# A change to a kernel

A Trainium2 kernel in raw Bass. Each change is traced through the code before it is run; then its result is given, and at the end why.

## The inputs

From the reference program:

~~~python
D_MODEL = 1024
BATCH = 1
SEQ = 256
DEPTH = 2
CHUNK = 64
EPS = 1e-6
GM_WIDTH = 1024
GM_GROUPS = 4
GM_BLOCK = 128
MLA_HEADS = 8
MLA_NOPE = 128
MLA_ROPE = 64
MLA_VDIM = 128
MLA_QK_DIM = MLA_NOPE + MLA_ROPE
MLA_Q_RANK = 384
MLA_KV_RANK = 256
MLA_WIDTH = MLA_HEADS * MLA_VDIM
ROPE_THETA = 10000.0
Q_BLOCK = 128
LRU_WIDTH = 1280
LRU_BLOCKS = 16
LRU_BW = LRU_WIDTH // LRU_BLOCKS
LRU_C = 8.0
CONV_W = 4
IN_SIZES = (GM_WIDTH, GM_WIDTH, GM_WIDTH, MLA_Q_RANK, MLA_KV_RANK, MLA_ROPE, MLA_WIDTH,
            LRU_WIDTH, LRU_WIDTH, D_MODEL, D_MODEL, D_MODEL)
N_IN = sum(IN_SIZES)
N_A = DEPTH // 2
N_B = DEPTH - N_A
POOL_WINDOWS = (2, 4, 8, 16)
POOL_GROUP = D_MODEL // len(POOL_WINDOWS)
N_HEADS = 16
HEAD_DIM = 64
N_KV_GROUPS = 4
HEADS_PER_GROUP = N_HEADS // N_KV_GROUPS
CMP_STRIDE = 16
CMP_LEN = 2 * CMP_STRIDE
CMP_HIDDEN = 128
SLC_BLOCK = 64
N_SELECT = 16
WINDOW = 512
Q_BLOCK_2 = 64
N_BRANCH = 3
ROPE_THETA_2 = 500000.0
ROT_DIM = HEAD_DIM // 4
D_FF = 2816
def setup_inputs(seed=0):
    out = dict(first_inputs(seed))
    for name, value in second_inputs(seed + 1).items():
        if name != "x":
            out[name + "_2"] = value
    return out
def setup_inputs(seed=0):
    import zlib
    import numpy as np
    out = dict(_drawn_inputs(seed))
    spreads = {}
    factors = {'gm_ln_g': 4.464,
     'gm_ln_b': 4.127,
     'gm_bs': 3.979,
     'mla_q_norm_g': 8.0,
     'mla_kv_norm_g': 8.0,
     'lru_b_a': 42.332,
     'lru_b_x': 24.612,
     'norm_kv_2': 8.0,
     'cmp_pos_k_2': 8.0,
     'cmp_pos_v_2': 4.129,
     'ffn_conv_b_2': 4.882,
     'norm_ple_2': 8.0}
    for name, (base, spread) in spreads.items():
        noise = np.random.default_rng([zlib.crc32(name.encode()), seed]).standard_normal(out[name].shape)
        drawn = base * np.exp(spread * noise) if base else spread * noise
        out[name] = __import__('jax').numpy.asarray(drawn.astype(out[name].dtype))
    for name, factor in factors.items():
        out[name] = (out[name] * factor).astype(out[name].dtype)
    return out
~~~

## The kernel

This version passes the check below. Parts that the changes do not touch are left out, as marked.

~~~python
import math
from collections import defaultdict
from contextlib import ExitStack
import numpy as np
import concourse.bass as bass
from concourse import mybir
F32 = mybir.dt.float32
F32R = mybir.dt.float32r
I32 = mybir.dt.int32
ACT = mybir.ActivationFunctionType
ALU = mybir.AluOpType
AX = mybir.AxisListType
P = 128
D = 1024
TOK = 256
TT = TOK // P
KT = D // P
L = 2
EPS = 1e-6
GM = 1024
GM_GROUPS = 4
QR, KVR, ROPE, NOPE, VD, HEADS = 384, 256, 64, 128, 128, 8
QKD = NOPE + ROPE
LRU = 1280
LT = LRU // P
# ... lines 26 to 38 left out
SW = 256
PIECE = 1024
RING = 6
SHIFT = 16
FF = 2816
FT = FF // P
# ... lines 45 to 68 left out
def weight_slots():
    out = []
    for l in range(L):
# ... lines 72 to 75 left out
    for l in range(L):
        out += [(8, 256)] * FT + ([(2, 512)] + [(4, 512)] * 5) * 2 + [(4, 512)] * 4
# ... lines 78 to 80 left out
SLOTS = STEPS = weight_slots()
# ... lines 82 to 85 left out
def place(slot):
    k, n = SLOTS[slot]
    return SHIFT if k in (3, 8) else 0
def halves(k):
    return (0, (k + 1) // 2), ((k + 1) // 2, k)
# ... lines 91 to 97 stand in the diff
NCONST = _at
def shape_constants():
    c = np.zeros((P, NCONST), np.float32)
    def put(name, value):
        c[:, CONST[name][0]:CONST[name][1]] = value
    put("ident", np.eye(P))
    put("ones", 1.0)
    s = np.zeros((P, P))
# ... lines 106 to 108 left out
    put("swap1", s)
    s = np.zeros((P, P))
# ... lines 111 to 113 left out
    put("swap2", s)
    inv = (np.float32(10000.0) ** (-np.arange(0, 64, 2, dtype=np.float32) / np.float32(64))).astype(np.float32)
    ang = (np.arange(TOK, dtype=np.float32)[None, :] * inv[:, None]).astype(np.float32)
    put("cos1", np.tile(np.cos(ang), (4, 1)))
    put("sin1", np.concatenate([-np.sin(ang), np.sin(ang)] * 2))
    q = np.arange(P)[:, None]
# ... lines 120 to 126 stand in the diff
    put("cmo1", np.where(e <= q + P, 0.0, -1e30))
    put("cmo0", np.where(e <= q, 0.0, -1e30))
    put("eps", EPS)
    d = np.arange(P) % 64
    inv2 = (np.float32(500000.0) ** (-np.arange(0, 16, 2, dtype=np.float32) / np.float32(16))).astype(np.float32)
    f = np.zeros((P, 4), np.float32)
    f[:, 0] = np.where(d < 16, inv2[d % 8], 0.0)
    f[:, 1] = np.where(d < 8, -1.0, np.where(d < 16, 1.0, 0.0))
    put("freq", f)
    t = np.arange(TOK)
    pools = []
    for win in (2, 4, 8, 16):
        a = ((t[:, None] <= t[None, :]) & (t[:, None] > t[None, :] - win)) / np.minimum(t[None, :] + 1, win)
        a = (a - np.eye(TOK)).astype(np.float32)
        pools += [a[0:P, 0:TOK], a[P:TOK, P:TOK]]
    return np.concatenate([c] + pools, axis=1)
LAYER_ROWS = (("pre", KT), ("qn", 3), ("kvn", 2), ("cw", CONV1 * LT), ("cb", LT),
              ("ba", LT), ("bx", LT), ("lam", LT))
ROW = {}
# ... lines 146 to 172 left out
    def bank(self, ring, j=0):
# ... lines 174 to 178 left out
def program(nc, slots, ins, out):
    ctx = ExitStack()
    with ctx:
        def sb(name, shape, dt=F32):
            return ctx.enter_context(nc.sbuf_tensor(name, shape, dt))
        def overlay(*plans):
# ... lines 185 to 188 left out
                        t = scope.enter_context(nc.sbuf_tensor(name or f"pad{number}_{len(made)}", shape, dt))
                        made[name or f"pad{number}_{len(made)}"] = t
# ... lines 191 to 196 stand in the diff
        cell = sb("cell", [P, 1])
        sink = sb("sink", [P, 8])
        decay = sb("decay", [P, L, LT])
        dt1 = sb("dt1", [P, 4, L, LT])
# ... lines 201 to 208 stand in the diff
        raw = [landing[f"raw{b}"] for b in range(RING)]
        w_lo = [sb(f"w_lo{b}", [P, PIECE + SHIFT], F32R) for b in range(RING)]
        hf = sb("hf", [P, 2, TOK])
        o = overlay(
            [("R", [P, LT, TOK], F32), ("I", [P, LT, TOK], F32),
             ("cqv", [P, 5, TOK], F32), ("c_hi", [P, 5, TOK], F32R), ("c_lo", [P, 5, TOK], F32R),
# ... lines 215 to 236 stand in the diff
             ("pb", [P, 2], F32), ("kcz", [P, 2, NG, 16], F32), ("posi", [P, TOK], I32), ("kcd", [P, 64], F32)],
            [kb(17), ("ident_r", [P, P], F32R), ("causal_r", [P, P], F32R), ("rtmp", [P, 2, TOK], F32),
             ("om", [P, 2, TT, 256], F32), ("otmp", [P, 2, 256], F32), ("Tc", [P, TT, NH, 16], F32)],
            [kb(28), ("q2", [P, KT, TOK], F32), ("kr2", [P, 4, TOK], F32), ("kz", [P, 2, 4, 2, TOK], F32),
             ("h2_hi", [P, KT, TOK], F32R), ("h2_lo", [P, KT, TOK], F32R), ("gtT", [P, TOK], F32), ("tcT", [P, NG, TOK], F32),
             kb(1), ("w1", [P, 2, 16, P], F32), ("cc", [P, 2 * NG + 1, TOK], F32), ("w2", [P, 2, P], F32), ("ge", [P, 4, 60], F32),
             ("ang", [P, 4, TOK], F32), ("vcz", [P, NG, 256], F32)],
            [kb(56), ("t1T", [P, 4, 4, P], F32), ("t0T", [P, 4, 2, P], F32)],
            [kb(78), ("T1", [P, 2, 4, 2, TOK], F32), ("T0", [P, 2, 4, 2, P], F32)],
            [kb(103), (None, [P, 496], F32), ("TcP", [P, TT, NH, 32], F32)],
        )
        ps = [ctx.enter_context(nc.psum_tensor(f"bank{b}", [P, 512], F32)) for b in range(8)]
        sems = {n: ctx.enter_context(nc.semaphore(n)) for n in (
            [f"raw_full{b}" for b in range(RING)] + ["hi_done", "w_split", "w_begun"]
            + [f"full{b}" for b in range(8)] + [f"free{b}" for b in range(8)]
            + ["const_in", "const_first", "x_in0", "x_in1", "post_in", "final_in", "rows_zero", "rows_in", "rows_first", "rows_pool", "par_ready", "x_part", "sq_part",
# ... lines 253 to 257 left out
               "tanh_ready", "gates_ready", "sqrt_ask", "sqrt_done", "m_f", "m_ready", "gate_ready", "decay_part",
# ... lines 259 to 261 left out
               "o_split", "final_ready", "nsa_zero", "masks_r", "h2_ready", "t_max", "tc_ready", "tc_exp", "tc_done", "o_ready", "pool_in", "pos_set", "ht_hi", "ht_ready"])}
# ... lines 263 to 265 left out
        q, qr, kn, vm, kr, krz, xc, zc = o["q"], o["qr"], o["kn"], o["vm"], o["kr"], o["krz"], o["xc"], o["zc"]
        S1, S0, p0T, p1T, zb, yb_hi, yb_lo = (o[k] for k in ("S1", "S0", "p0T", "p1T", "zb", "yb_hi", "yb_lo"))
        vT, lng, lnb, uz, yc_hi, yc_lo = (o[k] for k in ("vT", "lng", "lnb", "uz", "yc_hi", "yc_lo"))
        rec = o["rec"]
        G, ya_hi, ya_lo, ws, wsT, bs = (o[k] for k in ("G", "ya_hi", "ya_lo", "ws", "wsT", "bs"))
# ... lines 271 to 276 left out
        p_in, pf, p_hi, p_lo, pool_a, pt = (o[k] for k in ("p_in", "pf", "p_hi", "p_lo", "pool_a", "pt"))
        y2_hi, y2_lo, ua, ug, sg = (o[k] for k in ("y2_hi", "y2_lo", "ua", "ug", "sg"))
# ... lines 279 to 283 left out
        ident_r, causal_r, h2_hi, h2_lo, gtT = (o[k] for k in ("ident_r", "causal_r", "h2_hi", "h2_lo", "gtT"))
# ... lines 285 to 288 left out
        def piece_of(slot, half):
            piece = 2 * slot + half
            k0, k1 = halves(SLOTS[slot][0])[half]
            return piece, piece % RING, (k1 - k0) * SLOTS[slot][1]
        def weights(t, slot, b, size=PIECE):
            first = place(slot) if b % 2 == 0 else SHIFT - place(slot)
            return t[b][:, first:first + size]
# ... lines 296 to 298 left out
        def _(sp):
# ... lines 300 to 404 left out
            for t in range(TT):
                for half in range(2):
                    cols = slice(half * 512, (half + 1) * 512)
                    sp.wait_ge(sems["out_ready"], 2 * t + half + 1)
                    sp.dma_start(out[0, t * P:(t + 1) * P, cols], m_t[:, t, cols]).then_inc(sems["stored"], 16)
# ... lines 410 to 424 left out
        def _(pool):
# ... lines 426 to 477 left out
            pool.wait_ge(sems["yc_ready"], LT * L)
# ... lines 479 to 493 left out
            pool.wait_ge(sems["f_ready"], 2 + FT)
# ... lines 495 to 500 left out
            pool.wait_ge(sems["sq_part"], 4 + 8 * L + 16)
            pool.dma_start(final_b[:, :], ins["norm_final_2"].partition_broadcast(P)).then_inc(sems["final_in"], 16)
        @block.tensor
        def _(pe):
# ... lines 505 to 511 left out
            def three(out_, lh, ll, rh, rl, start, stop, begins=False):
                first = pe.matmul(out_, lh, rh, start=start, stop=False)
                if begins:
                    begun(first)
                pe.matmul(out_, lh, rl, start=False, stop=False)
                return pe.matmul(out_, ll, rh, start=False, stop=stop)
            def plain(c0, width=P):
                return lambda t, k, n: t[:, k * n + c0:k * n + c0 + width]
            def features(j, job, cols, act, k0=0, start=True, stop=True, ready=None, tiles=KT,
                         only=(0, 1), last_use=True, width=P):
# ... lines 522 to 524 left out
                banks = [w.bank("J", job + t) for t in range(len(cols))]
# ... lines 526 to 530 left out
                for half, k, ka in parts:
                    if k == ka:
                        b = half_ready(slot, half)
                    if ready:
                        pe.wait_ge(sems[ready], w.value(ready, k0 + k + 1 - tiles))
                    for t, col in enumerate(cols):
# ... lines 537 to 540 left out
                        if k == parts[-1][1] and stop:
                            mm.then_inc(sems[f"full{banks[t]}"], 1)
            def queries(j, job):
                slot = w.n["S"] + j
                for half, n in ((0, 2), (1, 1)):
                    banks = [w.bank("J", job + 2 * half + t) for t in range(n)]
# ... lines 547 to 556 left out
            def tokens(j, job, act, k0=0, start=True, stop=True, ready=None, tiles=KT, only=(0, 1)):
                slot = w.n["S"] + j
                k_tiles, n = SLOTS[slot]
                banks = [w.bank("J", job + t) for t in range(TT)]
                if start and 0 in only:
                    for t, bank in enumerate(banks):
                        pe.wait_ge(free[bank], w.turn("J", job + t))
                for half in only:
                    ka, kb = halves(k_tiles)[half]
                    b = half_ready(slot, half)
                    for k in range(ka, kb):
                        if ready:
                            pe.wait_ge(sems[ready], w.value(ready, k0 + k + 1 - tiles))
                        for t in range(TT):
                            hi, lo = (a[:, k0 + k, t * P:(t + 1) * P] for a in act)
                            cols = slice((k - ka) * n, (k - ka + 1) * n)
                            mm = three(ps[banks[t]][:, 0:n], hi, lo, weights(w_hi, slot, b)[:, cols], weights(w_lo, slot, b)[:, cols],
                                       start and k == 0, stop and k == k_tiles - 1, k == ka and t == 0)
                            if stop and k == k_tiles - 1:
                                mm.then_inc(sems[f"full{banks[t]}"], 1)
            def tokens_in_turn(parts, job, act, between=None):
                for t in range(TT):
                    bank = w.bank("J", job + t)
                    if parts[0][1] == 0:
                        pe.wait_ge(free[bank], w.turn("J", job + t))
                    for j, k0 in parts:
                        if between and (t, j) == (1, parts[1][0]):
                            between()
                        slot = w.n["S"] + j
                        k_tiles, n = SLOTS[slot]
                        for half, (ka, kb) in enumerate(halves(k_tiles)):
                            b = half_ready(slot, half)
                            first_piece = (j, half) == (parts[0][0], 0)
                            for k in range(ka, kb):
                                hi, lo = (a[:, k0 + k, t * P:(t + 1) * P] for a in act)
                                cols = slice((k - ka) * n, (k - ka + 1) * n)
                                mm = three(ps[bank][:, 0:n], hi, lo, weights(w_hi, slot, b)[:, cols], weights(w_lo, slot, b)[:, cols],
                                           k0 + k == 0, (j, k) == (parts[-1][0], k_tiles - 1),
                                           k == ka and first_piece == (t == 0))
                    mm.then_inc(sems[f"full{bank}"], 1)
# ... lines 597 to 643 left out
            def keys_values(j, job, act):
                slot = w.n["S"] + j
                bs_ = [half_ready(slot, half) for half in range(2)]
                hi, lo = ([weights(t, slot, b).rearrange("p (h n) -> p h n", h=4) for b in bs_] for t in (w_hi, w_lo))
                for t in range(4):
                    bank = w.bank("J", job + t)
                    pe.wait_ge(free[bank], w.turn("J", job + t))
                    for k in range(2):
                        mm = three(acc(bank), hi[k][:, t, 0:NOPE], lo[k][:, t, 0:NOPE],
                                   act[0][:, k, :], act[1][:, k, :], k == 0, k == 1)
                    mm.then_inc(sems[f"full{bank}"], 1)
                for t in range(TT):
                    bank = w.bank("J", job + 4 + t)
                    pe.wait_ge(free[bank], w.turn("J", job + 4 + t))
                    for k in range(2):
# ... lines 659 to 665 stand in the diff
            pe.wait_ge(sems["rows_first"], 16 * len(FIRST_ACT))
            pe.wait_ge(sems["rows_pool"], 16 * len(FIRST_POOL))
            transposes([rows[:, 0, :]])
            for l in range(L):
                turn_x(between=16 if l else 0)
                for i in range(5):
                    features(0, 0, TWO, h, ready="h_ready")
# ... lines 673 to 690 left out
                pe.wait_ge(sems["conv_ready"], w.taken("conv_ready", LT))
                pe.wait_ge(sems["gate_in"], w.taken("gate_in", 16 * 2 * len(gate_pieces())))
                for t in range(LT):
# ... lines 694 to 776 left out
                def half_wide(act, between=None):
                    for k in range(2):
                        tokens(k, 0, act, k0=4 * k, start=k == 0, stop=k == 1)
# ... lines 780 to 782 left out
                def spatial(tiles):
                    for t in tiles:
                        b = side()
                        for n in range(TT):
                            mm = pe.matmul(ps[b][:, n * P:(n + 1) * P], vT[:, n, t * P:(t + 1) * P],
                                           wsT[:, t * GM_GROUPS // KT, :], start=True, stop=True)
# ... lines 789 to 795 left out
                wide_square("a", (ya_hi, ya_lo), "y_ready")
                wide_square("gb", h)
                wide_square("b", (yb_hi, yb_lo))
                pe.drain().then_inc(sems["b_used"], w.given("b_used"))
                wide_square("gc", h)
                w.go("yc_ready", LT)
# ... lines 802 to 806 left out
                for n in range(2):
                    for j, (k, tiles) in enumerate(PROJ_C):
                        if n == 1 and j == 2:
                            turn_merged(0)
                        tokens(j, 2 * n, (yc_hi, yc_lo), k0=k, start=j == 0, stop=j == 2,
                               ready=None if n else "yc_ready", tiles=LT)
# ... lines 813 to 828 stand in the diff
                pe.wait_ge(sems["p_ready2"], l + 1)
                bs_ = [half_ready(w.n["S"], half) for half in range(2)]
                for u, (n, t) in enumerate(QUARTERS):
                    bank = w.bank("J", u)
                    pe.wait_ge(free[bank], w.turn("J", u))
                    for k in range(2):
                        hi, lo = (a[:, 2 * l + k, t * P:(t + 1) * P] for a in (p_hi, p_lo))
                        cols = slice(n * 512, (n + 1) * 512)
                        mm = three(ps[bank][:, :], hi, lo, weights(w_hi, w.n["S"], bs_[k])[:, cols], weights(w_lo, w.n["S"], bs_[k])[:, cols],
# ... lines 838 to 841 left out
            for t in range(TT):
                pe.wait_ge(sems["x_part"], 4 * (L - 1) + 2 * t + 2)
                turn_token(t, x)
            turned_all()
            def pooled(g):
# ... lines 847 to 849 left out
                for t in range(TT):
                    for k in range(2):
                        pe.wait_ge(sems["h_ready"], w.value("h_ready", 2 * g + k + 1 - KT))
                        slot = w.n["S"]
                        cols = slice((2 * (g % 2) + k) * SW, (2 * (g % 2) + k + 1) * SW)
                        tok = slice(t * P, (t + 1) * P)
                        mm = three(ps[bank][:, t * SW:(t + 1) * SW], h_hi[:, 2 * g + k, tok], h_lo[:, 2 * g + k, tok],
                                   weights(w_hi, slot, b)[:, cols], weights(w_lo, slot, b)[:, cols], k == 0, k == 1, g % 2 == 0 and t == 0 and k == 0)
# ... lines 858 to 885 left out
            def gate_by_token():
                at = w.n["ht_ready"]
                banks = [w.bank("J", t) for t in range(TT)]
                def piece(half, t):
                    slot = w.n["S"]
                    b = half_ready(slot, half)
                    ka, kb = halves(SLOTS[slot][0])[half]
                    if half == 0:
                        pe.wait_ge(free[banks[t]], w.turn("J", t))
# ... lines 895 to 901 stand in the diff
                turn_tile(1)
                piece(1, 0)
# ... lines 904 to 912 stand in the diff
                    ple_product(1)
                turn_x()
                for i in range(FT // 2):
                    features(0, 0, TWO, h, ready="h_ready")
                    features(1, 2, TWO, h)
                    w.go("S", 2), w.go("J", 4)
                w.go("f_ready", FT)
                for n in range(2):
                    for j, (k, tiles) in enumerate(DOWN[:4] if n else DOWN):
                        tokens(j, 2 * n, (y2_hi, y2_lo), k0=k, start=j == 0, stop=j == 5,
                               ready=None if n else "f_ready", tiles=FT)
                    if n:
                        tokens_in_turn([(4, DOWN[4][0]), (5, DOWN[5][0])], 2, (y2_hi, y2_lo), first_tile)
# ... lines 926 to 929 left out
            k0 = w.n["K"]
            def job(name):
                assert w.n["K"] == k0 + NSA_AT[name], name
# ... lines 933 to 1046 left out
            def project2(groups, order, turn=None):
                for g in groups:
                    pe.wait_ge(sems["o_split"], g + 1)
                    for half in range(2):
# ... lines 1051 to 1053 left out
                        for at, (n, t) in enumerate(order):
                            u = QUARTERS.index((n, t))
                            bank = w.bank("J", u)
                            if k == 0:
# ... lines 1058 to 1064 stand in the diff
            query(0)
            b = job("gates")
            pe.wait_ge(free[gate_job % 4], gate_job // 4 + 2)
# ... lines 1068 to 1077 left out
            pe.wait_ge(sems["masks_r"], 1)
# ... lines 1079 to 1123 left out
        def _(act):
            w = Walk(act, "act")
            def hi(j, half, ahead=2):
                slot = w.n["S"] + j + ahead
                if slot < len(SLOTS):
                    piece, b, size = piece_of(slot, half)
                    act.wait_ge(sems[f"raw_full{b}"], landed(piece))
                    act.copy(weights(w_hi, slot, b, size), weights(raw, slot, b, size)).then_inc(sems["hi_done"], 1)
# ... lines 1132 to 1158 left out
            def root(t):
                act.wait_ge(sems["sq_part"], w.value("sq_part"))
                act.wait_ge(sems["sq_bias"], w.taken("sq_bias"))
                act.activation(st[:, 6 + t:7 + t], st[:, 2 * t + 1:2 * t + 2], ACT.Sqrt, bias=st[:, 4 + t:5 + t],
                               scale=1.0 / D).then_inc(sems["root"], w.given("root"))
            def split_h(gain, keep=None):
                for k in range(KT):
# ... lines 1166 to 1170 left out
                    act.activation(h_hi[:, k, :], ps[b][:, (k // 4) * TOK:(k // 4 + 1) * TOK], ACT.Identity, scale=gain(k))\
                        .then_inc(sems["h_hi_done"], w.given("h_hi_done"))
                w.go("h_ready", KT)
                if keep:
                    keep()
                    act.wait_ge(sems["h_ready"], w.value("h_ready"))
                    for k in range(4):
                        act.activation(m[:, k:k + 5:4, :], ps[w.bank("K", k)][:, :].rearrange("p (a n) -> p a n", a=2),
                                       ACT.Identity).then_inc(free[w.bank("K", k)], 1)
# ... lines 1180 to 1182 left out
            def split_token(t, gain):
                for k in range(KT):
                    b = w.bank("K", k % 2)
                    if k < 2:
                        act.wait_ge(full[b], w.turn("K", k))
# ... lines 1188 to 1194 stand in the diff
            act.wait_ge(sems["rows_zero"], 1)
            for name, n in FIRST_ACT:
                act.dma_start(rows[ROW[name]:ROW[name] + n, 0, :], layer_rows(0, name)).then_inc(sems["rows_first"], 16)
# ... lines 1198 to 1213 left out
            def high_yc(i, tile0):
                t = dyn(i, 1, tile0)
                act.wait_ge(sems["yc_f"], w.taken("yc_f"))
                act.copy(yc_hi[:, t, :], R[:, t, :]).then_inc(sems["yc_hi_done"], w.given("yc_hi_done"))
            for l in range(L):
# ... lines 1219 to 1221 left out
                for i in range(5):
# ... lines 1223 to 1227 left out
                    for n in range(2):
                        hi(0, n)
                        first_of("J", n, xc[:, dyn(i, 2, n), :], ACT.Identity,
                                 bias=par[:, bass.ds(l * P + (i * 2 + (ROW["cb"] + n)), 1)],
                                 scale=par[:, bass.ds(l * P + (i * 2 + (ROW["cw"] + 3 * LT + n)), 1)])
# ... lines 1233 to 1252 left out
                for t in range(LT):
# ... lines 1254 to 1259 left out
                    if t == 4:
                        for k in range(5):
                            act.wait_ge(sems["cq_f"], w.taken("cq_f"))
                            act.copy(c_hi[:, k, :], cqv[:, k, :]).then_inc(sems["c_hi_done"], w.given("c_hi_done"))
# ... lines 1264 to 1269 left out
                    act.activation(R[:, t, :], R[:, t, :], ACT.Tanh,
                                          scale=decay[:, bass.ds(l, 1), t])\
# ... lines 1272 to 1310 left out
                def y_tile(k, t, hi_part):
                    act.wait_ge(free[w.bank("K", k)], w.turn("K", k) + 1)
                    act.copy(hi_part[:, t, :], hf[:, t % 2, :]).then_inc(sems["y_hi_done"], w.given("y_hi_done"))
# ... lines 1314 to 1351 left out
                def high_ya():
                    for t in range(KT):
                        act.wait_ge(sems["y_f"], w.taken("y_f"))
                        act.copy(ya_hi[:, t, :], hf[:, t % 2, :]).then_inc(sems["y_hi_done"], w.given("y_hi_done"))
# ... lines 1356 to 1378 left out
                def high_merged(n):
                    for u in range(2):
# ... lines 1381 to 1387 stand in the diff
                    for j in range(1, 5):
                        act.wait_ge(free[w.bank("J", -j)], w.turn("J", -j) + 1)
# ... lines 1390 to 1405 left out
                for n in range(2):
                    if n == 0:
                        high_merged(1)
                        if l == L - 1:
                            for j in range(L):
                                act.wait_ge(sems["pf_ready"], w.taken("pf_ready"))
                                for f in range(2):
                                    ins_ = act.copy(p_hi[:, 2 * j + f, :], pf[:, 2 * j + f, :])
# ... lines 1414 to 1443 left out
            def ffn(l):
# ... lines 1445 to 1451 left out
                for i in range(FT // 2):
                    for s, (dst, c0) in enumerate(((ua, 0), (ug, FT))):
                        for n in range(2):
                            if s == n == 0:
                                act.wait_ge(sems["f_ready"], w.taken("f_ready", 2))
                            first_of("J", 2 * s + n, dst[:, n, :], ACT.Identity,
                                     bias=col(i * 2 + (conv_row(l, 3) + c0 + n)),
                                     scale=col(i * 2 + (conv_row(l, 2) + c0 + n)))
# ... lines 1460 to 1486 left out
                for n in range(2):
# ... lines 1488 to 1493 left out
                    for t in range(TT):
                        if n == 0:
                            act.wait_ge(sems["inverse"], w.value("root", t - 1))
                        evac("J", 2 * n + t, G_t[:, t, n * 512:(n + 1) * 512], ACT.Sigmoid, width=512,
                             scale=st[:, 10 + t:11 + t])
# ... lines 1499 to 1508 left out
            k0 = w.n["K"]
            def at(name):
                return NSA_AT[name] - (w.n["K"] - k0)
            def second_slot():
# ... lines 1513 to 1519 stand in the diff
                        .then_inc(sems["h_hi_done"], w.given("h_hi_done"))
            for j in range(6):
# ... lines 1522 to 1526 left out
                for n in range(2):
# ... lines 1528 to 1530 left out
                    if j < 2:
                        for g_ in range(2):
                            src = ps[b][64 * g_:64 * g_ + 64, 0:TOK]
                            act.activation(cc[0:64, 5 * j + 2 * n + g_, :], src, ACT.Identity)
                            ins_ = act.activation(cc[64:P, 5 * j + 2 * n + g_, 0:TOK - 1], src[:, 1:TOK], ACT.Identity)
# ... lines 1536 to 1544 left out
                if j == 3:
                    act.wait_ge(sems["gelu_ask"], w.taken("gelu_ask"))
                    act.activation(ge[:, 2:4, :], ge[:, 2:4, :], ACT.Tanh, scale=math.sqrt(2 / math.pi))\
# ... lines 1548 to 1557 left out
            for n in range(4):
                ins_ = act.activation(vcz[32 * n:32 * n + NCMP, :, HD * n:HD * n + HD],
                                      ps[b][0:NCMP, 0:256].rearrange("p (g d) -> p g d", g=NG), ACT.Identity)
# ... lines 1561 to 1563 left out
            def query(i):
                for n in range(2):
                    if i < 2:
                        hi(i, n)
                    evac("J", 2 * i + n, q2[:, 2 * i + n, :], scale=SCALE2)
# ... lines 1569 to 1582 left out
                    evac("K", at(f"X{g}.{n}"), t1T[:, n, :, :].rearrange("p b n -> p (b n)"), width=512)
                evac("K", at(f"X{g}.5"), t0T[:, 2:4, :, :].rearrange("p a b n -> p (a b n)"), width=512)
            def high_o(g):
# ... lines 1586 to 1592 stand in the diff
            preload(ACT.Exp)
            exps2(0)
            exps2(1)
# ... lines 1596 to 1624 left out
        def _(dve):
            w = Walk(dve, "dve")
            def lo(j, half, ahead=2):
                slot = w.n["S"] + j + ahead
                if slot < len(SLOTS):
                    piece, b, size = piece_of(slot, half)
                    dve.wait_ge(sems["hi_done"], piece + 1)
                    dve.tensor_tensor(weights(w_lo, slot, b, size), weights(raw, slot, b, size), weights(w_hi, slot, b, size).bitcast(F32),
                                      ALU.subtract).then_inc(sems["w_split"], 1)
# ... lines 1634 to 1641 left out
            def scaled_x(t):
                inverse(t)
                for half in range(2):
                    cols = slice(half * 512, (half + 1) * 512)
                    dve.tensor_scalar(G_t[:, t, cols], x[:, t, cols], st[:, 8 + t:9 + t], None, ALU.mult)\
# ... lines 1647 to 1651 left out
            def low_h(gain, keep=False, between=None):
                for k in range(KT):
# ... lines 1654 to 1657 left out
                    dve.scalar_tensor_tensor(h_lo[:, k, :], ps[b][:, (k // 4) * TOK:(k // 4 + 1) * TOK], gain(k),
                                             h_hi[:, k, :].bitcast(F32), ALU.mult, ALU.subtract)\
# ... lines 1660 to 1664 left out
                w.go("K", KT // 2)
            def low_token(t, gain):
                for k in range(KT):
# ... lines 1668 to 1674 stand in the diff
                    dve.sem_inc(free[w.bank("K", k)], 1)
                w.go("K", 2)
            def add_x_bank(n, t, u):
# ... lines 1678 to 1699 left out
            def decay_input():
                lam = par[:, 0:2 * P].rearrange("p (l n) -> p l n", l=2)[:, :, ROW["lam"]:ROW["lam"] + LT]
# ... lines 1702 to 1719 left out
            def begin(t):
# ... lines 1721 to 1726 left out
                dve.reciprocal(rec[:, :, :], rec[:, :, :]).then_inc(sems["dve_step"], w.given("dve_step"))
# ... lines 1728 to 1748 left out
            for l in range(L):
# ... lines 1750 to 1786 left out
                dve.drain().then_inc(sems["conv_ready"], LT)
# ... lines 1788 to 1876 left out
                def low_y(t, lo_part, hi_part):
                    dve.wait_ge(sems["y_hi_done"], w.taken("y_hi_done"))
                    dve.tensor_tensor(lo_part[:, t, :], hf[:, t % 2, :], hi_part[:, t, :].bitcast(F32),
                                             ALU.subtract).then_inc(sems["y_ready"], w.given("y_ready"))
# ... lines 1881 to 1922 left out
                dve.memset(wsT[64:P, :, 0:64], 0.0).then_inc(sems["wsT_ready"], w.given("wsT_ready"))
# ... lines 1924 to 1962 left out
                def all_ya():
                    ya_tile(0)
                    for t in range(KT):
                        if t + 1 < KT:
                            ya_tile(t + 1)
                        low_y(t, ya_lo, ya_hi)
# ... lines 1969 to 1984 left out
                def set_merged(n, t):
                    b = w.bank("J", t)
                    cols = slice(n * 512, (n + 1) * 512)
                    dve.wait_ge(full[b], w.turn("J", t))
                    dve.tensor_tensor(m_t[:, t, cols], G_t[:, t, cols], ps[b][:, :], ALU.mult).then_inc(free[b], 1)
                def add_merged(n, t, j=None):
                    j = t if j is None else j
                    b = w.bank("J", j)
                    cols = slice(n * 512, (n + 1) * 512)
                    both = hf[:, :, :].rearrange("p a n -> p (a n)")
                    dve.wait_ge(full[b], w.turn("J", j))
                    dve.tensor_tensor(both, G_t[:, t, cols], ps[b][:, :], ALU.mult).then_inc(free[b], 1)
                    dve.wait_ge(free[b], w.turn("J", j) + 1)
                    return dve.tensor_tensor(m_t[:, t, cols], m_t[:, t, cols], both, ALU.add)
                def low_merged(n):
                    for u in range(2):
# ... lines 2001 to 2008 stand in the diff
                    w.go("K", 2)
                none = lambda n, t: None
# ... lines 2011 to 2032 left out
                if l == L - 1:
                    for n in range(L):
# ... lines 2035 to 2041 left out
                    for n in range(L):
# ... lines 2043 to 2051 left out
                def add_y(n, t):
                    b = w.bank("J", 2 * n + t)
                    dve.wait_ge(free[b], w.turn("J", 2 * n + t) + 1)
                    cols = slice(n * 512, (n + 1) * 512)
# ... lines 2056 to 2080 left out
            def flat(t):
                return t.rearrange("p a n -> p (a n)")
# ... lines 2083 to 2108 left out
            def ffn(l, finish):
# ... lines 2110 to 2116 left out
                for i in range(FT // 2):
# ... lines 2118 to 2136 left out
                    for n in range(2):
                        dve.wait_ge(sems["f_hi_done"], w.taken("f_hi_done"))
                        t = dyn(i, 2, n)
                        dve.tensor_tensor(y2_lo[:, t, :], ua[:, n:n + 1, :], y2_hi[:, t, :].bitcast(F32),
                                                 ALU.subtract).then_inc(sems["f_ready"], w.given("f_ready"))
# ... lines 2142 to 2161 left out
                for n in range(2):
# ... lines 2163 to 2169 left out
                    for t in range(TT):
                        cols = slice(n * 512, (n + 1) * 512)
# ... lines 2172 to 2353 left out
                        .then_inc(sems["o_ready"], w.given("o_ready"))
            def low_o(g):
                ring = score_ring(f"C{g}")
# ... lines 2357 to 2364 stand in the diff
            two_masks = [cst[:, CONST[k][0]:CONST[k][0] + 32].rearrange("p (t k) -> p t k", t=2).unsqueeze(2)
                         .to_broadcast([P, TT, NH, 16]) for k in ("cmo0", "cmp0")]
# ... lines 2367 to 2386 left out
            dve.tensor_tensor(tc32, tc32, cm[:, :].unsqueeze(2).to_broadcast([P, 32, 16]), ALU.subtract)\
# ... lines 2388 to 2426 left out
            def final(t):
                dve.wait_ge(sems["final_in"], 16)
                inverse(t)
                for half in range(2):
                    cols = slice(half * 512, (half + 1) * 512)
# ... lines 2432 to 2453 left out
~~~

## The check

Each version is built for the chip and then run in the instruction-level simulator with its race detector on. The run must end, and the outputs must be finite and agree with the reference within bounds. A version can fail by a data race, a semaphore race, a deadlock, NaN or inf, wrong values, a read of memory that it has not written, or a refusal by the build. The simulator fills memory that was never written with NaN and refuses most reads of bytes that still belong to an earlier tile.

## Change 1, to the kernel above

~~~diff
--- before.py
+++ after.py
@@ -91,7 +91,7 @@
 CONST = {}
 _at = 0
 for _name, _n in (("ident", P), ("eps", 1), ("ones", P), ("swap1", P), ("swap2", P), ("cos1", TOK), ("sin1", TOK),
-                  ("mask1", TOK), ("mask0", P), ("causal1", TOK), ("cmp0", 16), ("cmp1", 16), ("cmo0", 16), ("cmo1", 16),
+                  ("mask1", TOK), ("mask0", P), ("causal1", P), ("cmp0", 16), ("cmp1", 16), ("cmo0", 16), ("cmo1", 16),
                   ("freq", 4)):
     CONST[_name] = (_at, _at + _n)
     _at += _n
@@ -120,7 +120,7 @@
     k = np.arange(TOK)[None, :]
     put("mask1", np.where(k // 64 <= (q + P) // 64, 0.0, -1e30))
     put("mask0", np.where(k[:, :P] // 64 <= q // 64, 0.0, -1e30))
-    put("causal1", np.where(k <= q + P, 0.0, -1e30))
+    put("causal1", np.where(k[:, :P] <= q, 0.0, -1e30))
     e = 16 * np.arange(16)[None, :] + 31
     put("cmp1", (e <= q + P) * 1.0)
     put("cmp0", (e <= q) * 1.0)
@@ -191,6 +191,8 @@
             return made
         def kb(n):
             return (None, [P, 256 * n], F32)
+        def steps(n):
+            return (None, [P, SHIFT * n], F32)
         cst = sb("cst", [P, NCONST])
         par = sb("par", [P, 7 * P])
         st = sb("st", [P, 12])
@@ -201,8 +203,9 @@
         sm = sb("sm", [P, 4, 16])
         ln = sb("ln", [P, 8])
         x = sb("x", [P, TT, D])
-        h_hi = sb("h_hi", [P, KT, TOK], F32R)
-        h_lo = sb("h_lo", [P, KT, TOK], F32R)
+        h_room = [sb(name, [P, KT * TOK + SHIFT], F32R) for name in ("h_hi", "h_lo")]
+        h_hi, h_lo = (t[:, 0:KT * TOK].rearrange("p (k n) -> p k n", n=TOK) for t in h_room)
+        s_hi, s_lo = (t[:, SHIFT:SHIFT + KT * TOK].rearrange("p (k n) -> p k n", n=TOK) for t in h_room)
         m = sb("m", [P, KT, TOK])
         w_hi = [sb(f"w_hi{b}", [P, PIECE + SHIFT], F32R) for b in range(RING)]
         landing = overlay([(f"raw{b}", [P, PIECE + SHIFT], F32) for b in range(RING)])
@@ -215,22 +218,22 @@
              ("wg", [P, 2, 2, len(PAIRS), P], F32), ("kr", [P, TOK], F32), kb(1),
              ("q", [P, HEADS, TOK], F32), ("qr", [P, 4, TOK], F32), ("kn", [P, HEADS, TOK], F32),
              ("vm", [P, TT, HEADS * VD], F32), ("krz", [P, 2, TOK], F32), ("xc", [P, LT, TOK], F32),
-             ("zc", [P, LT, TOK], F32)],
+             steps(2), ("zc", [P, LT, TOK], F32), ("rec", [P, 1, TOK], F32)],
             [kb(20), ("S1", [P, HEADS, TOK], F32), ("S0", [P, HEADS, P], F32), ("p0T", [P, HEADS, P], F32),
              ("p1T", [P, 2, 4, P], F32), ("zb", [P, HEADS, TOK], F32),
-             ("yb_hi", [P, KT, TOK], F32R), ("yb_lo", [P, KT, TOK], F32R),
+             steps(1), ("yb_hi", [P, KT, TOK], F32R), ("yb_lo", [P, KT, TOK], F32R),
              ("vT", [P, TT, GM], F32), ("lng", [P, GM], F32), ("lnb", [P, GM], F32),
-             ("uz", [P, KT, TOK], F32), ("rec", [P, 1, TOK], F32), ("wsT", [P, GM_GROUPS, P], F32),
-             ("bs", [P, GM_GROUPS, P], F32), ("yc_hi", [P, LT, TOK], F32R), ("yc_lo", [P, LT, TOK], F32R)],
-            [kb(20), ("G", [P, KT, TOK], F32), ("ya_hi", [P, KT, TOK], F32R), ("ya_lo", [P, KT, TOK], F32R)],
+             ("uz", [P, KT, TOK], F32), steps(14), ("wsT", [P, GM_GROUPS, P], F32),
+             ("bs", [P, GM_GROUPS, P], F32), ("yc_hi", [P, LT, TOK], F32R), steps(2), ("yc_lo", [P, LT, TOK], F32R)],
+            [kb(20), ("G", [P, KT, TOK], F32), steps(1), ("ya_hi", [P, KT, TOK], F32R), ("ya_lo", [P, KT, TOK], F32R)],
             [kb(20), ("ws", [P, GM_GROUPS, P], F32)],
             [kb(28), ("rows", [P, 7, P], F32)],
             [kb(28), ("pool_a", [P, 4, 3 * P], F32), ("pt", [P, TT, D], F32), ("scale_b", [P, D], F32)],
             [kb(78), ("final_b", [P, D], F32)],
-            [(None, [P, 9, TOK], F32), ("p_hi", [P, L * 2, TOK], F32R), ("p_lo", [P, L * 2, TOK], F32R), kb(3),
-             (None, [P, KT, TOK], F32),
-             ("y2_hi", [P, FT, TOK], F32R), ("y2_lo", [P, FT, TOK], F32R), ("ua", [P, 2, TOK], F32),
-             ("ug", [P, 2, TOK], F32), ("sg", [P, 2, TOK], F32)],
+            [(None, [P, 9, TOK], F32), steps(1), ("p_hi", [P, L * 2, TOK], F32R), ("p_lo", [P, L * 2, TOK], F32R),
+             ("sg", [P, 2, TOK], F32), steps(15), (None, [P, KT, TOK], F32),
+             steps(1), ("y2_hi", [P, FT, TOK], F32R), ("y2_lo", [P, FT, TOK], F32R), ("ua", [P, 2, TOK], F32),
+             ("ug", [P, 2, TOK], F32)],
             [("p_in", [P, L, TT, 256], F32), ("pf", [P, L * 2, TOK], F32)],
             [("cos2", [P, TOK], F32), ("sin2", [P, TOK], F32), ("vsw", [P, TT, 2, 256], F32), ("gt", [P, TT, 48], F32),
              ("nm", [P, 2, 16], F32), ("sums", [P, 2, 16], F32), ("rg", [P, 2, 16], F32), ("cm", [P, 32], F32),
@@ -659,7 +662,7 @@
                         mm = three(ps[bank][:, :], act[0][:, k, t * P:(t + 1) * P], act[1][:, k, t * P:(t + 1) * P],
                                    hi[k][:, :, NOPE:2 * P], lo[k][:, :, NOPE:2 * P], k == 0, k == 1, t == TT - 1)
                     mm.then_inc(sems[f"full{bank}"], 1)
-            h = (h_hi, h_lo)
+            h, s = (h_hi, h_lo), (s_hi, s_lo)
             TWO = [plain(0), plain(P)]
             pe.wait_ge(sems["const_first"], 16)
             busy(0, 24)
@@ -813,16 +816,16 @@
                     w.go("S", 3)
                 w.go("J", 4)
                 w.go("m_ready", KT)
-                tokens(0, 0, h, stop=False, ready="m_ready", only=(0,))
+                tokens(0, 0, s, stop=False, ready="m_ready", only=(0,))
                 turn_merged(1)
                 if l == L - 1:
                     pe.wait_ge(sems["p_in_done"], 16)
                     for n in range(L):
                         transposes([p_in[:, n, t, f * P:(f + 1) * P] for f in range(2) for t in range(TT)])
-                tokens(0, 0, h, stop=False, ready="m_ready", only=(1,))
-                tokens(1, 0, h, k0=4, start=False, ready="m_ready")
+                tokens(0, 0, s, stop=False, ready="m_ready", only=(1,))
+                tokens(1, 0, s, k0=4, start=False, ready="m_ready")
                 w.go("S", 2), w.go("J", 2)
-                tokens_in_turn([(0, 0), (1, 4)], 0, h)
+                tokens_in_turn([(0, 0), (1, 4)], 0, s)
                 w.go("S", 2), w.go("J", 2)
             w.go("f_ready", 2)
             def ple_product(l):
@@ -895,7 +898,7 @@
                     for k in range(ka, kb):
                         pe.wait_ge(sems["ht_ready"], at + KT * t + k + 1)
                         tok, cols = slice(t * P, (t + 1) * P), slice((k - ka) * 512, (k - ka + 1) * 512)
-                        three(ps[banks[t]][:, :], h_hi[:, k, tok], h_lo[:, k, tok], weights(w_hi, slot, b)[:, cols],
+                        three(ps[banks[t]][:, :], s_hi[:, k, tok], s_lo[:, k, tok], weights(w_hi, slot, b)[:, cols],
                               weights(w_lo, slot, b)[:, cols], k == 0, False, k == ka and (half == 0) == (t == 0))
                 piece(0, 0)
                 pe.wait_ge(free[w.bank("J", -1)], w.turn("J", -1) + 1)
@@ -904,9 +907,9 @@
                 piece(0, 1)
                 piece(1, 1)
                 w.go("ht_ready", 2 * KT)
-                tokens(1, 0, h, k0=4, start=False, ready="ht_ready")
+                tokens(1, 0, s, k0=4, start=False, ready="ht_ready")
                 w.go("S", 2)
-                tokens_in_turn([(0, 0), (1, 4)], 2, h)
+                tokens_in_turn([(0, 0), (1, 4)], 2, s)
                 w.go("S", 2), w.go("J", 4)
             def ffn(l):
                 if l:
@@ -1058,7 +1061,7 @@
                                 pe.wait_ge(free[bank], w.turn("J", u))
                             begins = at == 0 and (turn is None or (k == 2 * groups[0]) == (turn == 0))
                             cols = slice(n * 512, (n + 1) * 512)
-                            mm = three(ps[bank][:, :], h_hi[:, k, t * P:(t + 1) * P], h_lo[:, k, t * P:(t + 1) * P],
+                            mm = three(ps[bank][:, :], s_hi[:, k, t * P:(t + 1) * P], s_lo[:, k, t * P:(t + 1) * P],
                                        weights(w_hi, slot, b)[:, cols], weights(w_lo, slot, b)[:, cols], k == 0, k == KT - 1, begins)
                             if k == KT - 1:
                                 mm.then_inc(sems[f"full{bank}"], 1)
@@ -1188,7 +1191,7 @@
                     else:
                         act.wait_ge(sems["ht_ready"], w.value("ht_ready", k - 1))
                     at = (k // 2) * P
-                    act.activation(h_hi[:, k, t * P:(t + 1) * P], ps[b][:, at:at + P], ACT.Identity, scale=gain(k))\
+                    act.activation(s_hi[:, k, t * P:(t + 1) * P], ps[b][:, at:at + P], ACT.Identity, scale=gain(k))\
                         .then_inc(sems["ht_hi"], w.given("ht_hi"))
                 w.go("ht_ready", KT)
                 w.go("K", 2)
@@ -1381,7 +1384,7 @@
                         b = w.bank("K", u)
                         act.wait_ge(full[b], w.turn("K", u))
                         k = 4 * n + 2 * u
-                        act.copy(h_hi[:, k:k + 2, :].rearrange("p a n -> p (a n)"), ps[b][:, :])\
+                        act.copy(s_hi[:, k:k + 2, :].rearrange("p a n -> p (a n)"), ps[b][:, :])\
                             .then_inc(sems["m_hi_done"], w.given("m_hi_done"))
                     w.go("K", 2)
                 def evacuated_all():
@@ -1513,7 +1516,7 @@
                 hi(-1, 0), hi(-1, 1)
             split_h(lambda k: col(ROW2["kv"] + k), keep=second_slot)
             act.copy(ident_r[:, :], c["ident"])
-            act.copy(causal_r[:, :], c["causal1"][:, P:TOK]).then_inc(sems["masks_r"], 1)
+            act.copy(causal_r[:, :], c["causal1"]).then_inc(sems["masks_r"], 1)
             def split_h2(tiles):
                 for t in tiles:
                     act.activation(h2_hi[:, t, :], m[:, t, :], ACT.Identity, scale=col(ROW2["mix"] + KT + t))\
@@ -1586,7 +1589,7 @@
                 ring = score_ring(f"C{g}")
                 b = w.bank(*ring)
                 act.wait_ge(full[b], w.turn(*ring))
-                act.copy(h_hi[:, 2 * g:2 * g + 2, :].rearrange("p a n -> p (a n)"), ps[b][:, :])\
+                act.copy(s_hi[:, 2 * g:2 * g + 2, :].rearrange("p a n -> p (a n)"), ps[b][:, :])\
                     .then_inc(sems["o_hi_done"], w.given("o_hi_done"))
             for i in range(3):
                 query(i)
@@ -1668,7 +1671,7 @@
                     b = w.bank("K", k % 2)
                     at, tok = (k // 2) * P, slice(t * P, (t + 1) * P)
                     dve.wait_ge(sems["ht_hi"], w.taken("ht_hi"))
-                    dve.scalar_tensor_tensor(h_lo[:, k, tok], ps[b][:, at:at + P], gain(k), h_hi[:, k, tok].bitcast(F32),
+                    dve.scalar_tensor_tensor(s_lo[:, k, tok], ps[b][:, at:at + P], gain(k), s_hi[:, k, tok].bitcast(F32),
                                              ALU.mult, ALU.subtract).then_inc(sems["ht_ready"], w.given("ht_ready"))
                 dve.wait_ge(sems["ht_ready"], w.value("ht_ready"))
                 for k in range(2):
@@ -2001,8 +2004,8 @@
                         b = w.bank("K", u)
                         k = 4 * n + 2 * u
                         dve.wait_ge(sems["m_hi_done"], w.taken("m_hi_done"))
-                        dve.tensor_tensor(h_lo[:, k:k + 2, :].rearrange("p a n -> p (a n)"), ps[b][:, :],
-                                          h_hi[:, k:k + 2, :].rearrange("p a n -> p (a n)").bitcast(F32), ALU.subtract)\
+                        dve.tensor_tensor(s_lo[:, k:k + 2, :].rearrange("p a n -> p (a n)"), ps[b][:, :],
+                                          s_hi[:, k:k + 2, :].rearrange("p a n -> p (a n)").bitcast(F32), ALU.subtract)\
                             .then_inc(free[b], 1)
                         dve.wait_ge(free[b], w.turn("K", u) + 1)
                         dve.sem_inc(sems["m_ready"], w.given("m_ready", 2))
@@ -2357,8 +2360,8 @@
                 b = w.bank(*ring)
                 dve.wait_ge(full[b], w.turn(*ring))
                 dve.wait_ge(sems["o_hi_done"], w.taken("o_hi_done"))
-                dve.tensor_tensor(flat(h_lo[:, 2 * g:2 * g + 2, :]), ps[b][:, :],
-                                  flat(h_hi[:, 2 * g:2 * g + 2, :]).bitcast(F32), ALU.subtract)\
+                dve.tensor_tensor(flat(s_lo[:, 2 * g:2 * g + 2, :]), ps[b][:, :],
+                                  flat(s_hi[:, 2 * g:2 * g + 2, :]).bitcast(F32), ALU.subtract)\
                     .then_inc(free[b], 1)
                 dve.wait_ge(free[b], w.turn(*ring) + 1)
                 dve.sem_inc(sems["o_split"], 1)
~~~

### Trace

1. The diff, in order.
   - `causal1` shrinks from TOK to P columns (`CONST`, `NCONST`); `put("causal1", ...)` is recomputed.
   - `steps(n)` is a pad of 64·n bytes per partition.
   - `h_room` gains 64 bytes in each of two tensors. `h_hi`/`h_lo` view it from element 0, `s_hi`/`s_lo` from element 16.
   - Overlay plans: `zc` moves, `rec` goes from plan two to plan one, and pads enter before `yb_hi`, `wsT`, `yc_lo`, `ya_hi`, `p_hi` and `y2_hi`. `sg` moves to just after `p_lo`.
   - PE: `s` replaces `h` in the merged, token-gate and `project2` products.
   - Act and DVE: `split_token`, `high_merged`, `high_o` and their low halves write `s`.
   - The `causal_r` copy drops its slice. No semaphore changes.

2. Constant. Old columns P..2P-1 held k <= q+128, that is k-128 <= q. New columns 0..127 hold k <= q. Both are the same 128×128 triangle, and `c["causal1"]` now has the width of `causal_r`. Users in unprinted lines cannot be judged; the printed one closes.

3. Views. `h_room` has 8·256+16 = 2064 elements. `h` covers 0..2047 and `s` covers 16..2063, so neither is out of bounds. Slices such as `s_hi[:, k:k+2, :]` keep stride 256 inside one row, so the flattened 512-element view is legal. F32R with a `.bitcast(F32)` read is unchanged in kind, and 64 bytes keeps fp32 alignment.

4. Producers and consumers by name. Merged tiles: Act and DVE write `s`, and `tokens(0, 0, s, ...)` reads `s`. Token gate: `split_token`/`low_token` write `s`; `piece` and both later calls read `s`. Attention output: `high_o`/`low_o` write `s`, `project2` reads `s`. The printed products that kept `h` (`features`, `pooled`, `wide_square`) read what `split_h`/`low_h` write as `h`. One printed pair needs a check: the call `tokens_in_turn([(0, 0), (1, 4)], 0, s)` after the merged product. It follows a merged, unnormalised activation, and its operands come from the same tiles `high_merged` wrote. Names agree.

5. Does `s` tile k, which runs 16 columns into `h` tile k+1, clobber a live `h` tile? `s` tile 3 touches `h` tile 4, elements 1024..1039. `high_merged(0)` needs a transpose that PE issues as `turn_merged(0)` at n == 1, j == 2, after `wide_square("gc", h)`. The Trainium skill's TensorE page states that matmuls complete in program order, so those `h` reads are over. In NSA, queries come from `h2_hi`, and `high_o` waits for a score bank filled long after the key and value products. These close.

6. Plan one offsets in KiB: `R` 0–10, `I` 10–20, `cqv` 20, `c_hi` 25, `c_lo` 30, `wg` 35. `PAIRS` is not printed. Thirteen tile pairs cover 80-wide blocks in 128-wide tiles, making `wg` 26 KiB and putting `xc` at 93–103. That agrees with old `yc_hi` at 93 and `yc_lo` at 103. New: `zc` 103.125–113.125, `rec` 113.125–114.125.

7. Plan two, new: `yb_hi` 48.0625, `yb_lo` 56.0625, `vT` 64.0625, `lng` 72.0625, `lnb` 76.0625, `uz` 80.0625–88.0625, 14 steps to 88.9375, `wsT` to 90.9375, `bs` 90.9375–92.9375, `yc_hi` 92.9375–102.9375, `yc_lo` 103.0625–113.0625. `rec` lies beyond `yc_lo`. `yc_hi` tile t reaches back 64 bytes into `xc` tile t-1, as `yc_lo` does into `zc`, in ascending order.

8. In plan one, `bs` formerly met only `krz` (91–93); now its first 64 bytes meet the end of `vm` (83–91). Can its load precede the last read of `vm`? The load and its waits are left out, so this stays a possible race only.

9. Plan with `y2`. Old: 9 KiB pad, `p_hi` 9–13, `p_lo` 13–17, `kb(3)` to 20, pad to 28, `y2_hi` at 28. New: 9.0625, `p_hi` to 13.0625, `p_lo` 13.0625–17.0625, `sg` to 19.0625, 15 steps to 20, pad to 28, step, `y2_hi` 28.0625, `ug` ending at 76.0625, short of `final_b` at 78.

10. What else sits near 17? The plan `[kb(17), ("ident_r", [P, P], F32R), ("causal_r", ...), ("rtmp", ...), ...]` is untouched: `ident_r` 17–17.5, `causal_r` 17.5–18, `rtmp` 18–20. Old `p_lo` ended at 17.0 exactly. New `p_lo` ends at byte 17472, while `ident_r` begins at 17408. The shared 64 bytes are the last 16 columns of `p_lo[:, 3, :]` (tokens 240..255) and columns 0..15 of `ident_r`.

11. Is `p_lo` tile 3 live when `ident_r` is written? Both layers' `p_hi` are copied by Act at `if l == L - 1: for j in range(L)`, and DVE has its matching loop there. `ple_product(l)` reads `a[:, 2 * l + k, ...]`; tile 3 is l = 1, k = 1, read for t = 1. The printed call is inside PE's `ffn(l)`, under `if l:`, so it belongs to `ffn(1)`. Act writes `act.copy(ident_r[:, :], c["ident"])` during NSA set-up, after `split_h`. With one pooling layer first (N_A = 1) and one NSA layer second, NSA lies between the two `ffn` calls.

12. Values: columns 0..15 of the identity hold 1.0 at row p, column p for p < 16, zero elsewhere. So `p_lo[p, 3, 240+p]` becomes 1.0 where a rounding residual belonged. `three` multiplies the low activation by the high weight, adding a whole weight row to tokens 240..255 of the layer-1 product. All of it is finite.

13. Could the detector call this a race first? PE waits `masks_r` in NSA before later products, and Act's copy follows the first model's `p_lo` work through the `h_ready` chain. The accesses appear ordered. `sg` at 17.0625–19.0625 also meets `ident_r`, `causal_r` and `rtmp`, but it is `ffn` scratch with a separate lifetime.

14. Space: the overlay grows by up to 1152 bytes, `h_room` by 128, and `cst` shrinks by 512, a net of about 768 bytes. The total cannot be formed from the printed lines.

15. Weighing: the `p_lo`/`ident_r` overlap occurs on every schedule and damages data still to be read. The `bs`/`vm` overlap is only possible. The forecast is finite wrong values in the last sixteen tokens.

Verdict before the run: it gives wrong values (chance of passing: 13 in 100).

### Result

The version read memory that it had not written, or went out of bounds.

~~~text
RuntimeError: Attempt to read data for sbuf tensor p_lo (id: 92) accessed memory that's potentially conflicting with
  - ident_r (line 189, 
~~~

## Trying a fix

Steps 10 and 11 found this fault: the `steps(1)` before `p_hi` pushes the end of `p_lo` past 17 KiB, into `ident_r`, and Act writes `ident_r` before `ple_product(1)` reads `p_lo`. The message names both tensors and is cut. The repair is to end `p_lo` by 17 KiB without losing its 64-byte offset.

~~~diff
--- before.py
+++ after.py
@@ -231,6 +231,6 @@
             [kb(28), ("pool_a", [P, 4, 3 * P], F32), ("pt", [P, TT, D], F32), ("scale_b", [P, D], F32)],
             [kb(78), ("final_b", [P, D], F32)],
-            [(None, [P, 9, TOK], F32), steps(1), ("p_hi", [P, L * 2, TOK], F32R), ("p_lo", [P, L * 2, TOK], F32R),
-             ("sg", [P, 2, TOK], F32), steps(15), (None, [P, KT, TOK], F32),
+            [(None, [P, 9 * TOK - SHIFT], F32), ("p_hi", [P, L * 2, TOK], F32R), ("p_lo", [P, L * 2, TOK], F32R),
+             ("sg", [P, 2, TOK], F32), steps(17), (None, [P, KT, TOK], F32),
              steps(1), ("y2_hi", [P, FT, TOK], F32R), ("y2_lo", [P, FT, TOK], F32R), ("ua", [P, 2, TOK], F32),
              ("ug", [P, 2, TOK], F32)],
~~~

`p_hi` starts at 9152 bytes and `p_lo` ends at 17344, below `ident_r` at 17408, while 17 steps keep `y2_hi` at 28.0625 KiB. The plan with `cos2` and `kcd` ends near 8864 bytes, so it stays clear of `p_hi`. `p_hi` newly meets the end of `R` tile 8, but `R` tile 9 already shared its bytes. The total space is unchanged. What remains is a fault in `ffn(1)` or the final part, where `sg` reuses the bytes of `ident_r`. Chance of passing: 86 in 100.

The patched version passed the check.

The run confirms that `p_lo` and `ident_r` no longer share bytes; it passed in the simulator and was not run on a chip. The patch cures the fault and gives up no overlap and no part of the change: `y2_hi` keeps its place, and `p_hi` and `p_lo` still start 64 bytes off a KiB boundary, though now below it instead of above it. Moving the `kb(17)` plan up instead would push `Tc` past 28 KiB, into `q2`. The reuse of `ident_r`'s bytes by `sg` remains.

## Why change 1 failed

The deciding rule comes from the check: most reads of bytes that hold another tile's data are refused. Before the change, `p_lo` ended at byte 17408, exactly where `ident_r` starts, so the two plans met without sharing a byte.

A chip would be harmed too (not run): the two names share 64 bytes per partition of SBUF, so identity values would replace residuals that the product still reads.

The trace in hindsight. Steps 10 to 12 reached the right bytes and the right readers. The error is in step 15, "The forecast is finite wrong values", which ranked the damaged numbers above the simulator's refusal. The check says the simulator "refuses most reads of bytes that still belong to an earlier tile". The read is stopped when it is made, before any output can be compared. Step 12 worked out the values without asking whether the read would be allowed at all.

Step 13 closed the overlap of `sg` with `ident_r` by asserting "a separate lifetime", quoting no line. The patched version places `sg` at bytes 17344 to 19392, still over `ident_r`, and it passed, so the simulator reported nothing there. Step 8's possible race between `bs` and `vm` concerns plans that the patch does not touch, and it was not reported either.

To carry over. When a pad shifts a tensor inside overlaid plans, compare its new byte range, at both ends, with that of every tensor in the other plans whose lifetime meets it; a 64-byte overrun suffices. Under this simulator, which refuses most such overwritten reads, forecast a read like this one as a refusal, not as wrong values.
